# A change to a kernel

A Trainium2 kernel in raw Bass. Each change is traced through the code before it is run; then its result is given, and at the end why.

## The inputs

From the reference program:

~~~python
D_MODEL = 1024
BATCH = 1
SEQ = 128
DEPTH = 4
DEC_BATCH = 1
DEC_SEQ = 256
PAST_LEN = 128
GRID_W = 64
N_MIXERS = 3
N_ATTN_LAYERS = (DEPTH + 2) // 3
N_CONV_LAYERS = (DEPTH + 1) // 3
N_HGRN_LAYERS = DEPTH // 3
N_MOD = 9
N_NORMS = 6
D_FF = 2816
FFN_RES = 0.5
ATTN_HEADS = 16
ATTN_KV_HEADS = 4
ATTN_GROUPS = ATTN_HEADS // ATTN_KV_HEADS
HEAD_DIM = 64
ATTN_DIM = ATTN_HEADS * HEAD_DIM
WINDOW = 128
BLOCK = 128
ATTN_SCALE = HEAD_DIM ** -0.5
ROPE_BASE = 10000.0
ROPE_PAIRS_PER_AXIS = HEAD_DIM // 4
CONV_WIDTH = 3
HGRN_HEADS = 8
HGRN_DK = 128
HGRN_DV = D_MODEL // HGRN_HEADS
HGRN_FD = HGRN_HEADS * HGRN_DK
CHUNK = 16
EPS = 1e-6
kernel_name = 'hybrid_diffusion_prefix_trunk_step'
_drawn_inputs = setup_inputs
def setup_inputs(seed: int = 0) -> dict:
    key = jax.random.key(seed)
    ks = jax.random.split(key, 24)
    nrm = lambda k, shape, s: jax.random.normal(k, shape, jnp.float32) * s
    D = D_MODEL
    qkv_dim = ATTN_DIM + 2 * ATTN_KV_HEADS * HEAD_DIM
    return {
        'x_prompt': nrm(ks[0], (BATCH, SEQ, D), 1.0),
        'x_sample': nrm(ks[1], (DEC_BATCH, DEC_SEQ, D), 1.0),
        'cache_k': nrm(ks[2], (DEC_BATCH, N_ATTN_LAYERS, PAST_LEN, ATTN_KV_HEADS, HEAD_DIM), 1.0),
        'cache_v': nrm(ks[3], (DEC_BATCH, N_ATTN_LAYERS, PAST_LEN, ATTN_KV_HEADS, HEAD_DIM), 1.0),
        'state_hgrn': nrm(ks[4], (DEC_BATCH, N_HGRN_LAYERS, 2, HGRN_HEADS, HGRN_DK, HGRN_DV), 0.5),
        'c': nrm(ks[5], (DEC_BATCH, D), 1.0),
        'c_ctx': nrm(ks[6], (D,), 1.0),
        'w_ada': nrm(ks[7], (DEPTH, D, N_MOD * D), 0.5 * D ** -0.5),
        'b_ada': nrm(ks[8], (DEPTH, N_MOD * D), 0.01),
        'norm_g': 1.0 + nrm(ks[9], (DEPTH, N_NORMS, D), 0.05),
        'w_ffn_in': nrm(ks[10], (DEPTH, 2, D, 2 * D_FF), D ** -0.5),
        'w_ffn_out': nrm(ks[11], (DEPTH, 2, D_FF, D), D_FF ** -0.5),
        'w_attn_qkv': nrm(ks[12], (N_ATTN_LAYERS, D, qkv_dim), D ** -0.5),
        'w_attn_o': nrm(ks[13], (N_ATTN_LAYERS, ATTN_DIM, D), ATTN_DIM ** -0.5),
        'attn_sink': nrm(ks[14], (N_ATTN_LAYERS, ATTN_HEADS), 1.0),
        'w_conv_in': nrm(ks[15], (N_CONV_LAYERS, D, 3 * D), D ** -0.5),
        'conv_w': nrm(ks[16], (N_CONV_LAYERS, CONV_WIDTH, D), CONV_WIDTH ** -0.5),
        'conv_b': nrm(ks[17], (N_CONV_LAYERS, D), 0.01),
        'w_conv_out': nrm(ks[18], (N_CONV_LAYERS, D, D), D ** -0.5),
        'w_hgrn_in': nrm(ks[19], (N_HGRN_LAYERS, D, 3 * HGRN_FD + 2 * D), D ** -0.5),
        'hgrn_lb': nrm(ks[20], (2, DEPTH, HGRN_FD), 1.0),
        'hgrn_norm_g': 1.0 + nrm(ks[21], (N_HGRN_LAYERS, HGRN_DV), 0.05),
        'w_hgrn_out': nrm(ks[22], (N_HGRN_LAYERS, D, D), D ** -0.5),
    }
def setup_inputs(seed=0):
    import zlib
    import numpy as np
    out = dict(_drawn_inputs(seed))
    spreads = {}
    factors = {'state_hgrn': 8.0, 'attn_sink': 8.0, 'conv_b': 22.205, 'hgrn_norm_g': 17.066}
    for name, (base, spread) in spreads.items():
        noise = np.random.default_rng([zlib.crc32(name.encode()), seed]).standard_normal(out[name].shape)
        drawn = base * np.exp(spread * noise) if base else spread * noise
        out[name] = jnp.asarray(drawn.astype(out[name].dtype))
    for name, factor in factors.items():
        out[name] = (out[name] * factor).astype(out[name].dtype)
    return out
~~~

## The kernel

This version passes the check below. Parts that the changes do not touch are left out, as marked.

~~~python
from contextlib import ExitStack
import numpy as np
import concourse.bass as bass
from concourse import mybir
F32 = mybir.dt.float32
F32R = mybir.dt.float32r
I32 = mybir.dt.int32
ALU = mybir.AluOpType
ACT = mybir.ActivationFunctionType
AX_X = mybir.AxisListType.X
P = 128
D = 1024
# ... lines 13 to 15 left out
NT = T // P
DEPTH = 4
D_FF = 2816
FC = D_FF // P
# ... lines 20 to 33 left out
def host_constants():
# ... lines 35 to 58 left out
    attn = np.concatenate([rot, dup.reshape(P, -1), duprot.reshape(P, -1), cos, sin * sign,
# ... lines 60 to 68 left out
    return {"k_base": base, "k_attn": np.ascontiguousarray(attn), "k_masks": masks.reshape(P, -1)}
# ... lines 70 to 74 left out
def build(nc, ins, outs, n_sub=12):
    W = ins
    sub_kind = ["ffn", "attn", "ffn", "ffn", "conv", "ffn", "ffn", "hgrn", "ffn", "ffn", "attn", "ffn"][:n_sub]
    N_SUB = len(sub_kind)
# ... lines 79 to 82 left out
    def at_a(f):
        return 0 if f == 0 else 3 * f - 1 if f <= FC - 3 else 56 + 2 * (f - FC + 3)
    def at_b(f):
        return at_a(f) + 1
    def at_o(f):
        return 3 * f + 4 if f < FC - TAIL else 3 * FC - TAIL + f - (FC - TAIL)
    def ffn_blocks(s):
        layer, f = s // 3, (s % 3) // 2
        w_in, w_out = W["w_ffn_in"][layer, f], W["w_ffn_out"][layer, f]
        mine = [None] * (3 * FC)
        for c in range(FC):
            mine[at_a(c)] = col_block(w_in, c * P)
            mine[at_b(c)] = col_block(w_in, D_FF + c * P)
            mine[at_o(c)] = row_block(w_out, c)
        return [], mine
    def mixer_blocks(s):
        if sub_kind[s] == "attn":
            w_in, w_out = W["w_attn_qkv"][s // 9], W["w_attn_o"][s // 9]
            mine = [Phase(s, "qkv", 3, lambda i, j: col_block(w_in, (4 * i + j) * P))]
        elif sub_kind[s] == "conv":
            w_in, w_out = W["w_conv_in"][0], W["w_conv_out"][0]
            mine = [Phase(s, "conv_z", 4, lambda i, j: col_block(w_in, (2 * i + j // 2) * P + D + (j % 2) * D)),
                    Phase(s, "conv_g", 2, lambda i, j: col_block(w_in, (4 * i + j) * P))]
        else:
            w_in, w_out = W["w_hgrn_in"][0], W["w_hgrn_out"][0]
            mine = [Phase(s, name, 2, lambda i, j, n=n: col_block(w_in, (4 * i + j) * P + n * D))
                    for n, name in enumerate(("hgrn_q", "hgrn_v", "hgrn_ff", "hgrn_fb", "hgrn_g"))]
        return mine, [ph.src(i, j) for ph in mine for i in range(ph.groups) for j in range(4)] + [
            row_block(w_out, c) for c in range(DC)]
    phases, blocks, first_block, in_blocks, use_end, uses = [], [], [], [], [], [0] * 4
    for s in range(N_SUB):
        mine, srcs = ffn_blocks(s) if sub_kind[s] == "ffn" else mixer_blocks(s)
        first_block.append(len(blocks))
        at = len(blocks)
        for ph in mine:
            ph.block0, ph.use0 = at, list(uses)
            at += 4 * ph.groups
            uses = [u + ph.groups for u in uses]
        in_blocks.append(at - len(blocks))
        use_end.append(list(uses))
        phases.append(mine)
        blocks += srcs
    first_block.append(len(blocks))
    def n_blocks(s):
# ... lines 127 to 144 stand in the diff
        return [(u, 2 * (f % FOLD_F) + n) for n in range(2)] if u < u1 else []
    direct_units, used_before, slab_number, slab_freed, fold_number = {}, {}, {}, {}, {}
    used, directs, folds, taken = 4, 2, 0, []
    for s in range(N_SUB):
        for u in range(*units_of[s]):
            direct_units[u], used_before[u] = directs, used
            for k in range(DC):
                slab_number[u, k] = len(taken)
                if sub_kind[s] == "ffn":
                    folds += 2
                    fold_number[u, k] = folds
                    taken.append(("fold", folds))
                else:
                    taken.append(("half", used + 1 + k // (DC // 2)))
            directs += sub_kind[s] != "ffn"
            used += 1 if sub_kind[s] == "ffn" else 2
    fold_number_units = {u for u, k in fold_number}
    def turns_of(s):
        return {p + MIX_TURN: h // 2 for p, h in gaps_of(s).items() if h % 2 == 1}
    def ada_src(u, k):
        return W["w_ada"][u // N_MOD, k * P:(k + 1) * P, (u % N_MOD) * D:(u % N_MOD + 1) * D]
    def mod_cols(u):
        return slice(u * DC, (u + 1) * DC)
    def norm_col(s, post):
        return (s // 3 * N_NORMS + (s % 3) * 2 + post) * DC
    at = [16544]
    end_of_sbuf = 229344
    def place(name, shape, dt, offset=None):
        size = int(np.prod(shape[1:])) * 4
        size = (size + 31) // 32 * 32
        if offset is None:
            offset = at[0]
            at[0] += size
            assert at[0] <= end_of_sbuf, (name, at[0])
        return nc.alloc_sbuf_tensor_at(name, shape, dt, offset=offset)
    def pool_of(*spans):
        spans = [list(x) for x in spans]
        def put(name, shape, dt=F32):
            size = (int(np.prod(shape[1:])) * 4 + 31) // 32 * 32
            for sp in spans:
                if sp[0] + size <= sp[1]:
                    sp[0] += size
                    return place(name, shape, dt, sp[0] - size)
# ... lines 188 to 244 left out
    a_read, b_read, h2_hi_made, h2_lo_made = sem("a_read"), sem("b_read"), sem("h2_hi_made"), sem("h2_lo_made")
# ... lines 246 to 249 left out
    ada_turned, mods_made = sem("ada_turned"), sem("mods_made")
    s_ready, g_ready, cols_step = sem("s_ready"), sem("g_ready"), sem("cols_step")
# ... lines 252 to 256 left out
    hf_low, hf_high = sem("hf_low"), sem("hf_high")
    h_low_made, h_high_made, h_lo_made = sem("h_low_made"), sem("h_high_made"), sem("h_lo_made")
# ... lines 259 to 264 left out
    def stores_until(s):
        return 2 * sub_kind[:s].count("attn")
    def need(eng, signal, n):
        if n > 0:
            eng.wait_ge(signal, n)
# ... lines 270 to 371 left out
    def sp_core_start(sp, s):
        if sub_kind[s] == "attn":
# ... lines 374 to 381 left out
        elif sub_kind[s] == "hgrn":
            sp_hgrn_start(sp, s)
    def sp_core(sp, s):
        if sub_kind[s] == "attn":
# ... lines 386 to 389 left out
        elif sub_kind[s] == "hgrn":
            sp_hgrn_core(sp, s)
    def pe_core(pe, s):
# ... lines 393 to 395 left out
        if sub_kind[s] == "hgrn":
            pe_hgrn_core(pe, s)
        if sub_kind[s] != "attn":
# ... lines 399 to 474 left out
    def act_mix(act, ph, i, half):
# ... lines 476 to 486 left out
        elif ph.kind.startswith("hgrn"):
            act_hgrn_mix(act, ph, i, half)
    def act_core(act, s):
        A = nc.scalar.activation
        if sub_kind[s] == "hgrn":
            act_hgrn_core(act, s)
        if sub_kind[s] != "attn":
# ... lines 494 to 525 left out
    def dve_mix(dve, ph, i, half):
# ... lines 527 to 555 left out
        elif ph.kind.startswith("hgrn"):
            dve_hgrn_mix(dve, ph, i, half)
    def dve_core(dve, s):
        V = nc.vector
        if sub_kind[s] == "hgrn":
            dve_hgrn_core(dve, s)
        if sub_kind[s] != "attn":
# ... lines 563 to 615 left out
    def gp_mix(gp, ph, i):
        G = nc.gpsimd
        if ph.kind == "conv_g":
            for j in range(4):
                c = 4 * i + j
                gp.wait_ge(mix_hi_made, DC * mixer_number(ph.s) + c + 1)
                G.tensor_tensor(o_lo[:, c, :], tmp[:, j, :], o_hi[:, c, :].bitcast(F32),
                                ALU.subtract).then_inc(o_lo_made, 1)
    def gp_core(gp, s):
        G = nc.gpsimd
        if sub_kind[s] == "hgrn":
            gp_hgrn_core(gp, s)
        if sub_kind[s] != "attn":
            return
        a = attn_number(s)
        gp.wait_ge(attn_in, 16 * 5 * (a + 1))
        G.tensor_scalar(sink8[:, :], sink[:, :], 1.0 / SCALE, None, ALU.mult).then_inc(sink8_made, 1)
        for r in range(ROPE):
            gp.wait_ge(rope_rot, ROPE * a + r + 1)
            if r < KVH:
                gp.wait_ge(k_dup_copied, KVH * a + r + 1)
# ... lines 637 to 647 left out
    def sp_hgrn_core(sp, s):
        sp.wait_ge(sig_made, 4 * HG)
        sp.wait_ge(mods_made, units_end[s])
# ... lines 651 to 664 left out
    def pe_hgrn_core(pe, s):
        mm = nc.tensor.matmul
        pe.wait_ge(mods_made, units_end[s])
# ... lines 668 to 774 left out
    def act_hgrn_core(act, s):
# ... lines 776 to 780 left out
        act.wait_ge(mods_made, units_end[s])
# ... lines 782 to 926 left out
    def gp_hgrn_core(gp, s):
        G = nc.gpsimd
        mi = mixer_number(s)
        gp.wait_ge(mods_made, units_end[s])
        def body(i):
            for z in range(2):
                gp.wait_ge(k_init[z], 2 * i + 2)
                G.tensor_tensor(hg_ks[z][:, :], hg_kr[z][:, 0, :], hg_kr[z][:, 1, :], ALU.add).then_inc(k_step[z], 1)
            for lv in range(LEVELS):
                for z in range(2):
                    if lv == 0:
                        gp.wait_ge(q_step[z], Q_STEPS * i + 1)
                    gp.wait_ge(scr_done[z], SCORE_STEPS * i + 2 + lv)
                    gp.wait_ge(k_step[z], K_STEPS * i + 1 + 2 * lv)
# ... lines 941 to 946 left out
                    else:
                        gp.wait_ge(t_step[z], T_STEPS * i + 1 + lv)
# ... lines 949 to 954 left out
            for z in range(2):
                gp.wait_ge(var_read[z], i + 1)
                G.tensor_tensor(hg_r[z][:, 4:4 + NT], hg_r[z][:, 0:NT], m_half, ALU.pow).then_inc(root_made[z], 1)
            for z in range(2):
                gp.wait_ge(mix_hi_made, DC * mi + 2 * i + z + 1)
# ... lines 960 to 977 left out
    def _(sp):
        def load_block(b):
            need(sp, w_lo_made, b - RAW + 1)
# ... lines 981 to 997 left out
        def read_gains(s):
            sp.wait_ge(g_written, 16 * (s + 1))
            need(sp, og_made, 2 * NT * s)
            src = g_dram[s:s + 1].rearrange("s g c p -> s (g c p)").to_broadcast([P, 2 * D])
            sp.dma_start(g_rows[:, :, :].rearrange("p g d -> p (g d)"), src).then_inc(g_landed, 16)
        def sub_layer(s):
            b0 = first_block[s]
            slabs = {}
            if sub_kind[s] == "ffn":
                for f in range(FC):
# ... lines 1008 to 1013 left out
            for b in range(n_blocks(s)):
# ... lines 1015 to 1018 left out
                if sub_kind[s] == "ffn":
# ... lines 1020 to 1023 left out
            if sub_kind[s] != "ffn":
# ... lines 1025 to 1056 left out
    def _(pe):
# ... lines 1058 to 1068 left out
        def first_blocks(s, banks):
            b0, n = first_block[s], 2 * NT * (s + 1)
            for pair in range(DC // 2):
                pe.wait_ge(h_low_made if pair < 2 else h_high_made, n - 1 + pair % 2)
                for j, bank in enumerate(banks):
                    if pair == 0:
                        pe.wait_ge(w_lo_made, b0 + j + 1)
                    for k in (2 * pair, 2 * pair + 1):
                        for w in (w_hi, w_lo):
                            mm(psum[bank][:, 0:T], w[:, (b0 + j) % RING, k * P:(k + 1) * P], h_hi[:, k, :],
                               start=(k == 0 and w is w_hi), stop=False)
# ... lines 1080 to 1091 left out
            for n in range(2):
                last = mm(psum[2 * t + n][:, :], lo[:, tokens(t)], w_hi[:, b % RING, columns(n)], start=False,
                          stop=closes)
            return last
        def moving_out(s, c):
            if sub_kind[s] == "ffn":
                return h2_hi[:, c % H2, :], h2_lo[:, c % H2, :]
            return o_hi[:, c, :], o_lo[:, c, :]
        def out_ready(s, c):
            if sub_kind[s] == "ffn":
                pe.wait_ge(h2_lo_made, FC * ffn_number(s) + c + 1)
            else:
                pe.wait_ge(o_lo_made, DC * mixer_number(s) + c + 1 + CREDIT)
        def out_block(s, c, b, between=None):
            pe.wait_ge(w_lo_made, b + 1)
            out_ready(s, c)
            hi, lo = moving_out(s, c)
            for t in range(NT):
                last = out_tile(b, t, hi, lo, c == 0, False)
                if t == 1 and between is not None:
                    between()
            last.then_inc(block_done, 1)
        def turn_normed(e, t):
            for half in range(2):
                pe.wait_ge(hn_made, 2 * (NT * e + t) + half + 1)
                for k in range(4 * half, 4 * half + 4):
                    last = nc.tensor.transpose(psum[2 * t + half][:, k % 4 * P:(k % 4 + 1) * P],
                                               hn[:, t % 2, k * P:(k + 1) * P], ident)
                last.then_inc(hn_turned, 1)
        def out_tail(s, chunks, b):
            e = s + 1
            for t in range(NT):
                for n, c in enumerate(chunks):
                    if t == 0:
                        pe.wait_ge(w_lo_made, b + n + 1)
                        out_ready(s, c)
                    hi, lo = moving_out(s, c)
                    last = out_tile(b + n, t, hi, lo, False, n == TAIL - 1)
                    if t == NT - 1:
                        last.then_inc(block_done, 1)
                        if n == 0 and e < N_SUB:
                            turn_normed(e, 0)
                if t < NT - 1:
# ... lines 1135 to 1141 stand in the diff
                for q in range(4):
                    last = mm(psum[bank][32 * q:32 * q + 32, 0:ADA_COLS], cond[:, k, :],
                              slab(n)[:, q * ADA_COLS:(q + 1) * ADA_COLS], start=(n == 0), stop=(n == DC // 2 - 1),
                              tile_position=(0, 32 * q))
            last.then_inc(ada_used, 1)
        def fold_up(u, bank):
            pe.wait_ge(fold_made, fold_number[u, DC - 1])
            for g in range(2):
                for q in range(4):
                    last = mm(psum[bank][32 * q:32 * q + 32, 0:ADA_COLS], pick[:, g, :],
                              fold[:, g, q * ADA_COLS:(q + 1) * ADA_COLS], start=(g == 0), stop=(g == 1),
                              tile_position=(0, 32 * q))
            last.then_inc(ada_used, 1)
        def ada_turn(u, bank):
            if u in fold_number_units:
                pe.wait_ge(rows_copied, u + 1)
            else:
                pe.wait_ge(rows_made, direct_units.get(u, u) + 1)
            for c in range(2):
                out = psum[bank][:, 0:16].rearrange("p (q c g) -> p c q g", c=2, g=2)[:, c]
                last = mm(out, ada_rows[:, c * P:(c + 1) * P], sel, start=True, stop=True)
            last.then_inc(ada_turned, 1)
        def slab_landed(half):
            def slab(n):
                number = slab_number[half // 2, half % 2 * (DC // 2) + n]
                pe.wait_ge(ada_landed[number % (DC // 2)], 16 * (number // (DC // 2) + 1))
                return ada_raw[:, number % (DC // 2), :]
            return slab
        def ffn(s):
            b0, n0 = first_block[s], FC * ffn_number(s)
            folds = folds_of(s)
            for f in range(FC):
                if f == 0:
                    first_blocks(s, (6, 7))
                else:
                    pe.wait_ge(a_read, n0 + f)
                    in_block(b0 + at_a(f), 6)
                    pe.wait_ge(b_read, n0 + f)
                    in_block(b0 + at_b(f), 7)
                unit = folds.get(f)
                turn = None
                if unit is not None:
                    pe.wait_ge(a_read, n0 + f + 1)
                    fold_up(unit, 6)
                    turn = lambda u=unit: ada_turn(u, 6)
                if 1 <= f <= FC - TAIL:
                    out_block(s, f - 1, b0 + at_o(f - 1), turn)
                if unit is not None:
                    pe.wait_ge(mods_made, unit + 1)
            out_tail(s, range(FC - TAIL, FC), b0 + at_o(FC - TAIL))
        def mixer(s):
            b0, n_in = first_block[s], in_blocks[s]
            gaps, turns = gaps_of(s), turns_of(s)
            for p in range(n_in):
                if p == 1:
                    first_blocks(s, (0, 1))
                elif p > 1:
                    ph = [x for x in phases[s] if x.block0 <= b0 + p][-1]
                    pe.wait_ge(bank_free[p % 4], ph.use0[p % 4] + (b0 + p - ph.block0) // 4 + 1)
# ... lines 1201 to 1214 stand in the diff
                    pe.wait_ge(bank_free[x], use_end[s][x] + 1)
                pe.wait_ge(mods_made, units_end[s])
            elif sub_kind[s] == "hgrn":
                for z in range(2):
                    pe.wait_ge(st_copied[z], PAIRS + 1)
            for c in range(DC - TAIL):
                out_block(s, c, b0 + n_in + c)
            out_tail(s, range(DC - TAIL, DC), b0 + n_in + DC - TAIL)
        def turn(n, source, rows):
            bank = n % 4
            if n >= 4:
                pe.wait_ge(turn_copied_v if n % 2 == 0 else turn_copied_a, (n - 4) // 2 + 1)
            nc.tensor.transpose(psum[bank][:, 0:rows], source, base_k[0:rows, 0:rows]).then_inc(turn_done, 1)
        pe.wait_ge(consts_in, 16)
        pe.wait_ge(vec_in, 16 * 11)
        for n, rows in enumerate(VEC_ROWS):
            turn(n, vin[0:rows, n, :], rows)
        pe.wait_ge(turn_copied_v, 3)
        pe.wait_ge(turn_copied_a, 3)
        for t in range(NT):
            turn_normed(0, t)
        pe.wait_ge(cond_made, 3)
        for half in range(4):
            if half % 2 == 1:
                pe.wait_ge(rows_copied, half // 2 + 1)
            elif half > 0:
                pe.wait_ge(rows_made, half // 2)
            def slab(n, half=half):
                pe.wait_ge(ada_first_in[4 * half + n], 16)
                return ada_first[4 * half + n]
            ada_half(half, 6, slab)
            if half % 2 == 1:
                need(pe, mods_made, half // 2)
                ada_turn(half // 2, 7)
        pe.wait_ge(mods_made, 2)
        pe.wait_ge(picks_set, 3)
        for s in range(N_SUB):
            if sub_kind[s] == "ffn":
                ffn(s)
            else:
                mixer(s)
    @blk.scalar
    def _(act):
        A = nc.scalar.activation
        def split(b):
            if b >= len(blocks):
                return
            act.wait_ge(raw_landed[b % RAW], 16 * (b // RAW + 1))
            need(act, block_done, b - RING + 1)
            A(w_hi[:, b % RING, :], raw[:, b % RAW, :], ACT.Copy).then_inc(w_hi_made, 1)
        def ada_copy(half, bank):
            u = half // 2
            act.wait_ge(ada_used, used_before.get(u, 2 * u) + 1)
            need(act, ada_turned, u)
            A(ada_rows[:, :], psum[bank][:, 0:ADA_COLS], ACT.Copy).then_inc(rows_copied, 1)
        def ffn(s):
            b0, n0 = first_block[s], FC * ffn_number(s)
            folds = folds_of(s)
            split_to = 6
            for f in range(FC):
                for b in range(split_to, at_a(f) + 6):
                    split(b0 + b)
                split_to = max(split_to, at_a(f) + 6)
                act.wait_ge(block_done, b0 + at_a(f) + 1)
                need(act, b_read, n0 + f - 1)
                A(tmp[:, f % 2, :], psum[6][:, 0:T], ACT.Silu).then_inc(a_read, 1)
                split(b0 + split_to)
                split_to += 1
                if f in folds:
                    ada_copy(2 * folds[f], 6)
            for b in range(split_to, n_blocks(s) + 2):
                split(b0 + b)
        def mixer(s):
            b0, n_in = first_block[s], in_blocks[s]
            gaps = gaps_of(s)
            for ph in phases[s]:
                if ph.kind == "hgrn_q":
                    act_lower_bound(act)
                for i in range(ph.groups):
                    for half in range(2):
                        act_mix(act, ph, i, half)
                        p = ph.block0 - b0 + 4 * i + 2 * half
                        split(b0 + p + 6)
# ... lines 1298 to 1304 stand in the diff
        def out_squares(e, t):
            s = e - 1
            if t < NT - 1:
                act.wait_ge(acc_done, (NT - 1) * s + t + 1)
            else:
                act.wait_ge(block_done, first_block[e])
            for n in range(2):
                if n == 1:
                    act.wait_ge(og_made, 2 * (NT * s + t) + 1)
                number = square_number(e, t, n, False)
                act.wait_ge(squares_made, number - 2)
                A(junk[number % 3], psum[2 * t + n][:, :], ACT.Square, scale=1.0 / 32,
                  accum_out=o_ss[:, 2 * t + n:2 * t + n + 1]).then_inc(squares_made, 1)
        def y_squares(e, t):
            for n in range(2):
                if e == 0:
                    act.wait_ge(x_in, 32)
                else:
                    act.wait_ge(y_made, 2 * (NT * (e - 1) + t) + n + 1)
                number = square_number(e, t, n, True)
                need(act, squares_made, number - 2)
                A(junk[number % 3], y[:, t, columns(n)], ACT.Square, scale=1.0 / 32,
                  accum_out=y_ss[:, 2 * t + n:2 * t + n + 1]).then_inc(squares_made, 1)
        def modulate(e, t, half):
            act.wait_ge(hn_turned, 2 * (NT * e + t) + half + 1)
            act.wait_ge(s_ready, e + 1)
            if t == NT - 1 and half == 0:
                act.wait_ge(h_low_made, 2 * NT * (e + 1))
            g = group_of(t)
            for k in range(4 * half, 4 * half + 4):
                last = A(hf[:, t, k, :], psum[2 * t + half][:, k % 4 * P:(k % 4 + 1) * P], ACT.Identity,
                         bias=mod[:, 3 * e * DC + k, g:g + 1], scale=s_cols[:, k, g:g + 1])
            last.then_inc(hf_high if half else hf_low, 1)
        def boundary(e):
            if e > 0:
                out_squares(e, 0)
                y_squares_after(e, 0)
                out_squares(e, 1)
                if e < N_SUB:
                    modulate(e, 0, 0)
                y_squares_after(e, 1)
# ... lines 1346 to 1351 stand in the diff
                    modulate(e, 2, 1)
                    modulate(e, 2, 0)
            else:
                for t in range(NT):
                    y_squares(e, t)
                ada_copy(0, 6)
                split(0)
                ada_copy(2, 6)
                split(1)
                for t in range(NT - 1):
                    modulate(e, t, 0)
                    modulate(e, t, 1)
                modulate(e, 2, 1)
                modulate(e, 2, 0)
            if e < N_SUB:
                for b in range(2, 6):
                    split(first_block[e] + b)
        def y_squares_after(e, t):
            if e < N_SUB:
                y_squares(e, t)
        def turn_copy(n, dst, src):
            act.wait_ge(turn_done, n + 1)
            A(dst, src, ACT.Copy).then_inc(turn_copied_a, 1)
        for n, dst in ((1, b_cols[:, 128:256]), (3, g_cols[:, 0:128]), (5, misc[:, :])):
            turn_copy(n, dst, psum[n % 4][:, 0:VEC_ROWS[n]])
        act.wait_ge(turn_copied_a, 3)
        act.wait_ge(cond_made, 1)
        A(cond[:, :, 0], misc[:, CX:CX + DC], ACT.Silu).then_inc(cond_made, 1)
        A(cond[:, :, 1], misc[:, CC:CC + DC], ACT.Silu).then_inc(cond_made, 1)
        for s in range(N_SUB):
            boundary(s)
            if sub_kind[s] == "ffn":
                ffn(s)
            else:
                mixer(s)
        boundary(N_SUB)
    @blk.vector
    def _(dve):
        V = nc.vector
        def split(b):
            if b >= len(blocks):
                return
            dve.wait_ge(w_hi_made, b + 1)
            V.tensor_tensor(w_lo[:, b % RING, :], raw[:, b % RAW, :], w_hi[:, b % RING, :].bitcast(F32),
                            ALU.subtract).then_inc(w_lo_made, 1)
        def ada_add(half, bank):
            u = half // 2
            dve.wait_ge(ada_used, used_before.get(u, 2 * u) + 2)
            dve.wait_ge(rows_copied, u + 1)
            V.tensor_tensor(ada_rows[:, :], psum[bank][:, 0:ADA_COLS], ada_rows[:, :], ALU.add).then_inc(rows_made, 1)
# ... lines 1402 to 1410 left out
                else:
                    dve.wait_ge(fold_made, fold_number[u, k] - 3 + g)
                    V.scalar_tensor_tensor(out=acc, in0=slab, scalar=c, in1=acc, op0=ALU.mult,
                                           op1=ALU.add).then_inc(fold_made, 1)
        def mod_add(u, bank):
            dve.wait_ge(ada_turned, u + 1)
            bias = b_cols[:, mod_cols(u)].unsqueeze(2).to_broadcast([P, DC, 2])
            V.tensor_tensor(mod[:, mod_cols(u), :], psum[bank][:, 0:16].rearrange("p (c g) -> p c g", g=2), bias,
                            ALU.add).then_inc(mods_made, 1)
        def ffn(s):
            b0, n0 = first_block[s], FC * ffn_number(s)
            folds = folds_of(s)
            split_to = 6
            for f in range(FC):
                for b in range(split_to, at_a(f) + 7):
                    split(b0 + b)
                split_to = max(split_to, at_a(f) + 7)
                dve.wait_ge(a_read, n0 + f + 1)
                dve.wait_ge(block_done, b0 + at_b(f) + 1)
                need(dve, h2_lo_made, n0 + f - 1)
                V.tensor_tensor(tmp[:, 2 + f % 2, :], psum[7][:, 0:T], tmp[:, f % 2, :], ALU.mult).then_inc(b_read, 1)
                dve.wait_ge(b_read, n0 + f + 1)
                if f >= H2:
                    dve.wait_ge(block_done, b0 + at_o(f - H2) + 1)
                V.tensor_copy(h2_hi[:, f % H2, :], tmp[:, 2 + f % 2, :]).then_inc(h2_hi_made, 1)
                if f in folds:
                    mod_add(folds[f], 6)
                for u, k in slabs_at(s, f):
                    fold_slab(u, k)
            for b in range(split_to, n_blocks(s) + 2):
                split(b0 + b)
        def mixer(s):
            b0, n_in = first_block[s], in_blocks[s]
            gaps, turns = gaps_of(s), turns_of(s)
            for ph in phases[s]:
                if ph.kind == "hgrn_q":
                    dve_lower_bound(dve)
                for i in range(ph.groups):
                    for half in range(2):
                        dve_mix(dve, ph, i, half)
                        p = ph.block0 - b0 + 4 * i + 2 * half
                        split(b0 + p + 6)
# ... lines 1453 to 1461 stand in the diff
        def variance(ss, var, t, made):
            V.tensor_scalar(var[:, t:t + 1], ss[:, 2 * t:2 * t + 1], EPS, ss[:, 2 * t + 1:2 * t + 2], ALU.add,
                            ALU.add).then_inc(made, 1)
        def gated(e, t, halves):
            s = e - 1
            if t < NT - 1:
                dve.wait_ge(acc_done, (NT - 1) * s + t + 1)
            else:
                dve.wait_ge(block_done, first_block[e])
            dve.wait_ge(g_landed, 16 * e)
            for n in halves:
                if n == 0:
                    dve.wait_ge(squares_made, square_number(e, t, 0, False) + 1)
                V.tensor_tensor(og[:, t % 2, columns(n)], psum[2 * t + n][:, :], g_rows[:, group_of(t), columns(n)],
                                ALU.mult).then_inc(og_made, 1)
        def out_variance(e, t):
            dve.wait_ge(squares_made, square_number(e, t, 1, False) + 1)
            variance(o_ss, o_var_t, t, o_var_made)
        def residual(e, t):
            dve.wait_ge(og_made, 2 * (NT * (e - 1) + t) + 2)
            dve.wait_ge(o_r_made, NT * (e - 1) + t + 1)
            for n in range(2):
                V.scalar_tensor_tensor(out=y[:, t, columns(n)], in0=og[:, t % 2, columns(n)],
                                       scalar=o_r[:, t:t + 1], in1=y[:, t, columns(n)], op0=ALU.mult,
                                       op1=ALU.add).then_inc(y_made, 1)
        def y_variance(e, t):
            dve.wait_ge(squares_made, square_number(e, t, 1, True) + 1)
            variance(y_ss, y_var_t, t, y_var_made)
        def normed(e, t):
            dve.wait_ge(y_r_made, NT * e + t + 1)
            need(dve, y_made, 2 * (NT * (e - 1) + t) + 2 if e > 0 else 0)
            need(dve, hn_turned, 2 * (NT * e + t) - 2)
            for n in range(2):
                V.tensor_scalar(hn[:, t % 2, columns(n)], y[:, t, columns(n)], y_r[:, t:t + 1], None,
                                ALU.mult).then_inc(hn_made, 1)
        def hi_of(e, t, half):
            dve.wait_ge(hf_high if half else hf_low, NT * e + t + 1)
            ks = slice(4 * half, 4 * half + 4)
            V.tensor_copy(h_hi[:, ks, tokens(t)], hf[:, t, ks, :]).then_inc(h_high_made if half else h_low_made, 2)
        def hi_last(e, half):
            t, g = NT - 1, group_of(NT - 1)
            dve.wait_ge(hn_turned, 2 * (NT * e + t) + half + 1)
            dve.wait_ge(s_ready, e + 1)
            if half == 1:
                dve.wait_ge(hf_high, NT * e + t + 1)
            for k in range(4 * half, 4 * half + 4):
                last = V.tensor_scalar(h_hi[:, k, tokens(t)], psum[2 * t + half][:, k % 4 * P:(k % 4 + 1) * P],
                                       s_cols[:, k, g:g + 1], mod[:, 3 * e * DC + k, g:g + 1], ALU.mult, ALU.add)
                if k % 2 == 1:
                    last.then_inc(h_high_made if half else h_low_made, 1)
        def lo_last(e, half):
            t, ks = NT - 1, slice(4 * half, 4 * half + 4)
            dve.wait_ge(hf_high if half else hf_low, NT * e + t + 1)
            dve.wait_ge(h_high_made if half else h_low_made, 2 * NT * (e + 1))
            V.tensor_tensor(h_lo[:, ks, tokens(t)], hf[:, t, ks, :], h_hi[:, ks, tokens(t)].bitcast(F32),
                            ALU.subtract).then_inc(h_lo_last, 1)
        def boundary(e):
            if e == 0:
                for t in range(NT):
                    y_variance(e, t)
                for t in range(NT):
                    normed(e, t)
                for u in range(2):
                    ada_add(2 * u + 1, 6)
                    mod_add(u, 7)
                    split(u)
                for t in range(NT - 1):
                    hi_of(e, t, 0)
                    hi_of(e, t, 1)
                hi_last(e, 0)
                hi_last(e, 1)
                lo_last(e, 1)
                lo_last(e, 0)
            elif e < N_SUB:
                gated(e, 0, (1, 0))
                out_variance(e, 0)
                residual(e, 0)
                y_variance(e, 0)
                normed(e, 0)
                gated(e, 1, (1, 0))
                out_variance(e, 1)
                residual(e, 1)
                hi_of(e, 0, 0)
                y_variance(e, 1)
                gated(e, 2, (1,))
                normed(e, 1)
                gated(e, 2, (0,))
                out_variance(e, 2)
                residual(e, 2)
# ... lines 1551 to 1556 stand in the diff
                hi_last(e, 1)
                lo_last(e, 1)
                lo_last(e, 0)
            else:
                for t in range(NT):
                    gated(e, t, (1, 0))
                    out_variance(e, t)
                    residual(e, t)
            if e < N_SUB:
                for b in range(2, 6):
                    split(first_block[e] + b)
        def turn_copy(n, dst, src):
            dve.wait_ge(turn_done, n + 1)
            V.tensor_copy(dst, src).then_inc(turn_copied_v, 1)
        V.memset(cond[:, :, :], 0.0).then_inc(cond_made, 1)
        V.memset(ones[:, :], 1.0).then_inc(consts_set, 1)
        V.memset(pick[:, :, :], 0.0).then_inc(picks_set, 1)
        dve.wait_ge(picks_set, 1)
        for g in range(2):
            V.memset(pick[:, g, g:g + 1], 1.0).then_inc(picks_set, 1)
        V.memset(m_half, -0.5).then_inc(consts_set, 1)
        for x in range(4):
            dve.sem_inc(bank_free[x], 1)
        for n, dst in ((0, b_cols[:, 0:128]), (2, b_cols[:, 256:288]), (4, g_cols[:, 128:192])):
            turn_copy(n, dst, psum[n % 4][:, 0:VEC_ROWS[n]])
        dve.wait_ge(turn_copied_v, 2)
        dve.wait_ge(turn_copied_a, 1)
        for s in range(N_SUB):
            boundary(s)
            if sub_kind[s] == "ffn":
                ffn(s)
            else:
                mixer(s)
        boundary(N_SUB)
    @blk.gpsimd
    def _(gp):
        G = nc.gpsimd
# ... lines 1594 to 1599 stand in the diff
            gp.wait_ge(cols_step, n)
            G.tensor_tensor(s_cols[:, :, :], s_cols[:, :, :], g, ALU.add).then_inc(s_ready, 1)
        def out_gains(s):
            gp.wait_ge(mods_made, 3 * s + 3)
            need(gp, g_written, 16 * s)
            g = g_cols[:, norm_col(s, 1):norm_col(s, 1) + DC].unsqueeze(1).to_broadcast([P, 2, DC])
            m = mod[:, mod_cols(3 * s + 2), :].rearrange("p c g -> p g c")
            if s % 3 == 1:
                G.tensor_tensor(g_out[:, :, :], m, g, ALU.mult).then_inc(g_ready, 1)
                return
            n = cols_n[0] = cols_n[0] + 1
            G.tensor_tensor(g_out[:, :, :], m, g, ALU.mult).then_inc(cols_step, 1)
            gp.wait_ge(cols_step, n)
            G.tensor_scalar(g_out[:, :, :], g_out[:, :, :], 0.5, None, ALU.mult).then_inc(g_ready, 1)
        def gains(s):
            out_gains(s)
            if s + 1 < N_SUB:
                scale_gains(s + 1)
        def out_root(e, t):
            gp.wait_ge(o_var_made, NT * (e - 1) + t + 1)
            G.tensor_tensor(o_r[:, t:t + 1], o_var_t[:, t:t + 1], m_half[:, 0:1], ALU.pow).then_inc(o_r_made, 1)
        def y_root(e, t):
            gp.wait_ge(y_var_made, NT * e + t + 1)
            G.tensor_tensor(y_r[:, t:t + 1], y_var_t[:, t:t + 1], m_half[:, 0:1], ALU.pow).then_inc(y_r_made, 1)
        def lo_half(e, t, half):
            gp.wait_ge(h_high_made if half else h_low_made, 2 * (NT * e + t) + 2)
            ks = slice(4 * half, 4 * half + 4)
            G.tensor_tensor(h_lo[:, ks, tokens(t)], hf[:, t, ks, :], h_hi[:, ks, tokens(t)].bitcast(F32),
                            ALU.subtract).then_inc(h_lo_made, 1)
        def boundary(e):
            if e == 0:
                for t in range(NT):
                    y_root(e, t)
                scale_gains(0)
                for t in range(NT - 1):
                    lo_half(e, t, 0)
                    lo_half(e, t, 1)
            elif e < N_SUB:
                for t in range(NT):
                    out_root(e, t)
                    y_root(e, t)
                gp.wait_ge(h_high_made, 2 * NT * e + 4)
                for t in range(NT - 1):
# ... lines 1643 to 1647 left out
        def ffn(s):
            n0 = FC * ffn_number(s)
            for f in range(FC):
                if f == FC - TAIL:
                    gains(s)
                gp.wait_ge(h2_hi_made, n0 + f + 1)
                G.tensor_tensor(h2_lo[:, f % H2, :], tmp[:, 2 + f % 2, :], h2_hi[:, f % H2, :].bitcast(F32),
                                ALU.subtract).then_inc(h2_lo_made, 1)
        def mixer(s):
            for ph in phases[s]:
                if ph.kind == "conv_g":
                    gains(s)
                for i in range(ph.groups):
                    gp_mix(gp, ph, i)
            if sub_kind[s] != "conv":
                gains(s)
            gp_core(gp, s)
        gp.sem_inc(o_lo_made, CREDIT)
        gp.wait_ge(turn_copied_a, 2)
        gp.wait_ge(turn_copied_v, 3)
        gp.wait_ge(consts_set, 2)
        for s in range(N_SUB):
            boundary(s)
            if sub_kind[s] == "ffn":
                ffn(s)
# ... lines 1673 to 1695 left out
~~~

## The check

Each version is built for the chip and then run in the instruction-level simulator with its race detector on. The run must end, and the outputs must be finite and agree with the reference within bounds. A version can fail by a data race, a semaphore race, a deadlock, NaN or inf, wrong values, a read of memory that it has not written, or a refusal by the build. The simulator fills memory that was never written with NaN and refuses most reads of bytes that still belong to an earlier tile.

## Change 1, to the kernel above

~~~diff
--- before.py
+++ after.py
@@ -127,18 +127,21 @@
         return first_block[s + 1] - first_block[s]
     def ffn_number(s):
         return sub_kind[:s].count("ffn")
-    units_of = {0: (2, 6), 1: (6, 8), 2: (8, 12), 3: (12, 16), 4: (16, 17), 5: (17, 21), 6: (21, 25), 7: (25, 26),
-                8: (26, 30), 9: (30, 34), 10: (34, 36), 11: (36, 36)}
+    units_of = {0: (2, 7), 1: (7, 8), 2: (8, 13), 3: (13, 17), 4: (17, 17), 5: (17, 22), 6: (22, 26), 7: (26, 26),
+                8: (26, 31), 9: (31, 36), 10: (36, 36), 11: (36, 36)}
     units_end = [units_of[s][1] for s in range(12)]
-    FOLD_F = 4
-    MIX_GAPS = {"attn": [1, 4, 6, 9], "conv": [5, 11], "hgrn": [5, 11]}
+    FOLD_F, FFN_UNITS = 4, 4
+    MIX_GAPS = {"attn": [2, 4], "conv": [], "hgrn": []}
     MIX_TURN = 2
     def gaps_of(s):
         u0, u1 = units_of[s]
         return {p: 2 * u0 + n for n, p in enumerate(MIX_GAPS[sub_kind[s]][:2 * (u1 - u0)])}
     def folds_of(s):
         u0, u1 = units_of[s]
-        return {FOLD_F * (u - u0 + 1): u for u in range(u0, u1)}
+        return {FOLD_F * (u - u0 + 1): u for u in range(u0, min(u1, u0 + FFN_UNITS))}
+    def late_fold(s):
+        u0, u1 = units_of[s]
+        return u0 + FFN_UNITS if sub_kind[s] == "ffn" and u1 - u0 > FFN_UNITS else None
     def slabs_at(s, f):
         u0, u1 = units_of[s]
         u = u0 + f // FOLD_F
@@ -1135,7 +1138,14 @@
                     last.then_inc(acc_done, 1)
             if e < N_SUB:
                 turn_normed(e, 1)
+                if late_fold(s) is not None:
+                    pe.wait_ge(a_read, FC * ffn_number(e))
+                    pe.wait_ge(b_read, FC * ffn_number(e))
+                    fold_up(late_fold(s), 6)
+                    ada_turn(late_fold(s), 7)
                 turn_normed(e, 2)
+                if late_fold(s) is not None:
+                    pe.wait_ge(mods_made, late_fold(s) + 1)
         def ada_half(half, bank, slab):
             for n in range(DC // 2):
                 k = (half % 2) * (DC // 2) + n
@@ -1201,14 +1211,14 @@
                     in_block(b0 + p, p % 4)
                 if p in turns:
                     pe.wait_ge(mods_made, turns[p])
-                    ada_turn(turns[p], 5)
+                    ada_turn(turns[p], 7)
                 if p in gaps:
                     half = gaps[p]
                     if half % 2 == 0:
                         pe.wait_ge(rows_made, direct_units[half // 2])
                     else:
                         pe.wait_ge(rows_copied, half // 2 + 1)
-                    ada_half(half, 4, slab_landed(half))
+                    ada_half(half, 6, slab_landed(half))
             pe_core(pe, s)
             if sub_kind[s] == "conv":
                 for x in range(4):
@@ -1298,7 +1308,7 @@
                         split(b0 + p + 7)
                         for q in (p, p + 1):
                             if q in gaps and gaps[q] % 2 == 0:
-                                ada_copy(gaps[q], 4)
+                                ada_copy(gaps[q], 6)
             act_core(act, s)
             for c in range(DC - TAIL):
                 split(b0 + n_in + c + 6)
@@ -1346,6 +1356,8 @@
                 out_squares(e, 2)
                 if e < N_SUB:
                     modulate(e, 0, 1)
+                    if late_fold(e - 1) is not None:
+                        ada_copy(2 * late_fold(e - 1), 6)
                     y_squares_after(e, 2)
                     modulate(e, 1, 0)
                     modulate(e, 1, 1)
@@ -1453,9 +1465,9 @@
                         split(b0 + p + 7)
                         for q in (p, p + 1):
                             if q in gaps and gaps[q] % 2 == 1:
-                                ada_add(gaps[q], 4)
+                                ada_add(gaps[q], 6)
                             if q in turns:
-                                mod_add(turns[q], 5)
+                                mod_add(turns[q], 7)
             dve_core(dve, s)
             for c in range(DC - TAIL):
                 split(b0 + n_in + c + 6)
@@ -1551,6 +1563,8 @@
                 hi_of(e, 0, 1)
                 y_variance(e, 2)
                 normed(e, 2)
+                if late_fold(e - 1) is not None:
+                    mod_add(late_fold(e - 1), 7)
                 hi_of(e, 1, 0)
                 hi_of(e, 1, 1)
                 hi_last(e, 0)
@@ -1594,6 +1608,8 @@
         cols_n = [0]
         def scale_gains(s):
             gp.wait_ge(mods_made, 3 * s + 2)
+            for signal, n in ((h_low_made, 2 * NT * s), (h_high_made, 2 * NT * s), (hf_low, NT * s), (hf_high, NT * s)):
+                need(gp, signal, n)
             g = g_cols[:, norm_col(s, 0):norm_col(s, 0) + DC].unsqueeze(2).to_broadcast([P, DC, 2])
             n = cols_n[0] = cols_n[0] + 1
             G.tensor_tensor(s_cols[:, :, :], mod[:, mod_cols(3 * s + 1), :], g, ALU.mult).then_inc(cols_step, 1)
~~~

### Trace

1. The hunks in order.
   - `units_of` moves units: s=0 makes 2..6, s=1 makes 7, s=2 8..12, s=3 13..16, s=5 17..21, s=6 22..25, s=8 26..30, s=9 31..35, the others none. `MIX_GAPS` shrinks, and `late_fold` names a fifth FFN unit.
   - PE `out_tail` gains `fold_up` into bank 6, `ada_turn` into bank 7, and waits on `a_read`, `b_read` and `mods_made`.
   - PE, ACT and DVE mixers move from banks 4/5 to 6/7.
   - ACT `boundary` gains `ada_copy` from bank 6. DVE `boundary` gains `mod_add` from bank 7.
   - GpSimd `scale_gains` gains four `need` waits.

2. Coverage of units. The ranges meet end to end from 2 to 36, and setup makes 0 and 1, so 12 × 3 = 36 units all appear once and in order. Late units exist where the count is 5: unit 6 (s=0), 12 (s=2), 21 (s=5), 30 (s=8), 35 (s=9). For s=3 and s=6 the count is 4, so `u1 - u0 > FFN_UNITS` is false.

3. Are the late unit's slabs folded in time? `slabs_at` gives `u0 + f // FOLD_F`. Unit 6 has f=16..19, two slabs each, which is DC = 8. FC is 22, so all are folded before the boundary; f=20 gives u=7, not below u1. `fold_up` waits `fold_number[u, DC - 1]`, filled for all FFN units. This closes. The start of `fold_slab`, which must protect `fold` from the prior `fold_up`, is left out; its printed counters follow the tables, and unit 5's `fold_up` at f=16 has finished before `mod_add(5)`, which precedes unit 6's slabs on DVE.

4. Can `gains(s)` ask for a unit made only later? `out_gains(s)` needs 3s+3 and `scale_gains(s+1)` needs 3s+5.
   - s=0: 5, reached at f=12; `gains` is called at f = FC - TAIL.
   - s=1: 8, from unit 7 in the same mixer.
   - s=2: 11, units 8..10 by f=12. s=3: 14, unit 13 at f=4.
   - s=4: 17, all made after s=3. s=5: 20, unit 19 at f=12.
   - s=6: 23, late 21 at boundary 6, then 22 at f=4. s=7: 26, made.
   - s=8: 29, unit 28 at f=12. s=9: 32, unit 31 at f=4. s=10: 35, made. s=11: 36.
   No request precedes its maker, and `s_ready` for boundary e never depends on that boundary's own late unit.

5. Does the boundary contain a cycle? At e=1, PE finishes `turn_normed(1, 1)`, which needs `normed(1, 1)` from DVE. That stands before anything on DVE that waits for the late unit. PE then waits `a_read` and `b_read` 22, both reached in ffn(0), and issues `fold_up(6, 6)`. ACT, after `modulate(1,0,1)`, waits `ada_used` at `used_before[6]+1` = 4+4+1 = 9, which is this fold's increment after four earlier folds. It raises `rows_copied` to 7. PE `ada_turn(6, 7)` waits `rows_copied` 7 and raises `ada_turned` to 7. DVE reaches `y_variance(1,2)` needing ACT's y squares, issued after `ada_copy`, which waits only on PE. DVE then does `normed(1,2)` and `mod_add(6,7)`, waiting `ada_turned` 7. PE `turn_normed(1,2)` needs `normed(1,2)`, issued before `mod_add`. PE's last wait, `mods_made` 7, follows `turn_normed(1,2)`. Nothing waits in a circle.

6. Boundary 10 repeats this with unit 35: `a_read` is FC × `ffn_number(10)`, all FFNs through s=9, and `mods_made` goes to 36. At e=9 the next sub-layer is an FFN using banks 6 and 7; `first_blocks` follows PE's wait for `mods_made` 31, so both bank reads are complete. The ACT read of bank 6 precedes the turn by `rows_copied`.

7. Does the late work share a bank with neighbours? Out tiles and transposes use `2 * t + n`, banks 0..5. The fold uses 6, the turn 7. The last readers of those are `a_read` on ACT and `b_read` on DVE, both waited. The Trainium skill's PSUM page makes any two engines on one bank × quadrant at once a collision; the accesses to 6 and to 7 are both ordered. `start` is true on each quadrant's first matmul, as in the existing fold. ACT writing `ada_rows` is held by `need(act, ada_turned, u)`.

8. The mixer at s=1. `gaps` = {2: 14, 4: 15}, `turns` = {6: 7}. At p=2 `rows_made` >= `direct_units[7]` = 2 holds from setup. Bank 6 and `ada_rows` are free through `mods_made` 7. `used` before unit 7 is 4+5 = 9, so ACT waits `ada_used` 10 and DVE 11. At p=4 PE waits `rows_copied` 8, ACT's copy of half 14. DVE `ada_add` raises `rows_made` to 3. At p=6 PE waits `mods_made` 7 and `rows_made` 3, then turns into bank 7. The loops `for q in (p, p + 1)` hit 2, 4 and 6 for both ACT and DVE. The counts fit.

9. Does attention's core reach bank 7 while `mod_add(7, 7)` reads it? In `dve` the add follows `dve_mix` of p=6, and `bank_free` from that half may be raised before it. Two more halves, p=8 and p=10, follow that one, mixed on ACT. The GpSimd lines tie the first rope steps to `k_dup_copied`, k data of the third group. The core's PE lines are left out and its bank waits cannot be checked. After the core, `first_blocks(2, (6, 7))` waits DVE's `h_low_made`, issued later on DVE's FIFO with its own completion waits.

10. Empty mixers: conv waits `mods_made` `units_end[4]` = 17, hgrn 26, both already reached with no gaps. Nothing hangs. The SP slab loads for mixers are left out; the number tables they draw from are rebuilt in unit order, and unit 7's slabs reuse slots freed by unit 6's folds.

11. The new `scale_gains` waits: at s'=1 they ask `h_low_made` 6, `h_high_made` 6, `hf_low` 3, `hf_high` 3. Boundary 0 gives `hi_of` 2+2 and `hi_last` 1+1 = 6, and three `modulate` calls per half. At s'=11 they ask 66 and 33, all from boundaries 0..10. Each is finished before `gains(s'-1)` blocks anything, and this orders the rewrite of `s_cols` after its ACT and DVE readers.

12. `mod` columns: late unit 6 writes 48..55, while boundary 1 reads unit 3's bias. Unit 6 is first read at boundary 2, after `s_ready` 3, which follows `mods_made` 8. Disjoint and ordered.

13. No fault follows from the printed lines. The riskiest new access is the late turn in bank 7, closed by `pe.wait_ge(b_read, FC * ffn_number(e))` before and `pe.wait_ge(mods_made, late_fold(s) + 1)` after. The remaining doubt is bank 7 in the unseen attention core, a possible race. The forecast is a pass.

Verdict before the run: it passes the check (chance of passing: 77 in 100).

### Result

The version passed the check. It also gave the right result on a Trainium2 chip.

## Why change 1 passed

A near version failed with a data race:

~~~text
RaceCondition: Single-core race (core 0)
WRITE(s_cols_75) without proper synchronization with prior op READ(s_cols_75) which is DVE instruction #1011, but this WRITE is only synchronized with DVE instructions through #1010.
Prior Instruction I-27854 : DVE TensorScalarPtr wait:S[s_ready]>=5 out=[dt.float32r@h_hi_50_set+256:[[3072, 128], [1, 128]]] in=[dt.float32@bank4_set:[[512, 128], [1, 128]], dt.float32@s_cols_75_set+1:[[16, 128], [1, 1]], dt.float32@mod_69_set+193:[[576, 128], [1, 1]]] op0=AluOpType.mult reverse0=False op1=AluOpType.add reverse1=False apply_transpose=False is_tensor_scalar_addr=False is_scalar_tensor_tensor=False is_tensor_tensor_scan=False negate_second_output=False 
[cut]
~~~

From that version to this one:

~~~diff
--- before.py
+++ after.py
@@ -1609,4 +1609,6 @@
         def scale_gains(s):
             gp.wait_ge(mods_made, 3 * s + 2)
+            for signal, n in ((h_low_made, 2 * NT * s), (h_high_made, 2 * NT * s), (hf_low, NT * s), (hf_high, NT * s)):
+                need(gp, signal, n)
             g = g_cols[:, norm_col(s, 0):norm_col(s, 0) + DC].unsqueeze(2).to_broadcast([P, DC, 2])
             n = cols_n[0] = cols_n[0] + 1
~~~

The easiest place to break was the rewrite of `s_cols` for sub-layer 5. GpSimd runs `scale_gains(5)` inside the conv mixer of sub-layer 4, while the readers of the old columns are in boundary 4: ACT `modulate` and DVE `hi_last`.

In the kernel before the change, unit 16 was made in that mixer (`4: (16, 17)`). DVE's `mod_add` came after `hi_last` and `lo_last` on its queue, and these wait for ACT's `hf_high` and `hf_low`, so `gp.wait_ge(mods_made, 3 * s + 2)`, here 17, also covered the readers. Now `3: (13, 17)` makes unit 16 at f=16 of the FFN before, and 17 can be reached before boundary 4. The printed GpSimd boundary wait `2 * NT * e + 4` is 28 and covers only the first two tiles.

The near version lacks only the added `need` loop. Its message names this pair: the read waits `s_ready` 5, takes `s_cols` at +1 and `mod` at +193, which is `hi_last(4, 0)` with k=0, g=1.

With the loop, GpSimd asks for 30 on `h_low_made` and `h_high_made` and 15 on `hf_low` and `hf_high`, the full totals of boundaries 0 to 4. No wait cycle results, since what those readers need from GpSimd, such as `s_ready` 5 and the roots of boundary 4, stands earlier in GpSimd's order. The deciding rule, that a rewrite waits for the completion of every reader on another engine, is in the message and the code.

The trace in hindsight. The forecast was right. Step 11 decided it: it counts 6 and 3 per boundary and says the waits put the rewrite of `s_cols` after its readers.

Step 11 is false in "Each is finished before `gains(s'-1)` blocks anything": in sub-layer 4 `hi_last(4, 0)` may still be pending, as the near run shows. Step 8 is false in "hit 2, 4 and 6 for both ACT and DVE": ACT acts at 2 only, DVE at 4 and 6. Step 10 is false in "unit 7's slabs reuse slots freed by unit 6's folds": with four slots, only its first four do.

Step 13 ranked bank 7 riskiest and missed the lost `mods_made` ordering. Steps 3, 9 and 10 rested on left-out lines; the pass settles the open bank 7 doubt in the simulator.

To carry over. When the production of a value moves earlier, check whether waits on its counter also ordered a buffer rewrite after older readers. Here `mods_made` stopped covering the readers of `s_cols`, so waits on the readers' own counters had to do it.
